# A change to a kernel

A Trainium2 kernel in Tile for eight cores. Each change is traced through the code before it is run; then its result is given, and at the end why.

## The inputs

From the reference program:

~~~python
D_MODEL = 1024
BATCH = 1
SEQ = 2048
DEPTH = 1
HG_HEADS = 8
HG_DK = 128
HG_DV = D_MODEL // HG_HEADS
HG_CHUNK = 64
RET_HEADS = 8
RET_DV = D_MODEL // RET_HEADS
RET_DK = RET_DV // 2
RET_CHUNK = 128
ROPE_BASE = 10000.0
EPS = 1e-6
HG_Q = HG_HEADS * HG_DK
HG_V = HG_HEADS * HG_DV
RET_Q = RET_HEADS * RET_DK
RET_V = RET_HEADS * RET_DV
SPLITS = [HG_Q, HG_Q, HG_V, HG_V, RET_Q, RET_Q, RET_V, RET_V, D_MODEL, D_MODEL]
D_IN = sum(SPLITS)
kernel_name = "hybrid_hgrn2_retention_gated_block"
_drawn_inputs = setup_float32
def setup_float32(seed: int = 0) -> dict:
    key = jax.random.key(0)
    ks = jax.random.split(key, 12)
    f32 = jnp.float32
    x = jax.random.normal(ks[0], (BATCH, SEQ, D_MODEL), f32)
    c = jax.random.normal(ks[1], (BATCH, D_MODEL), f32)
    norm_g = 1.0 + 0.05 * jax.random.normal(ks[2], (DEPTH, D_MODEL), f32)
    w_ada = 0.5 * D_MODEL ** -0.5 * jax.random.normal(ks[3], (DEPTH, D_MODEL, 3 * D_MODEL), f32)
    b_ada = 0.02 * jax.random.normal(ks[4], (DEPTH, 3 * D_MODEL), f32)
    w_in = D_MODEL ** -0.5 * jax.random.normal(ks[5], (DEPTH, D_MODEL, D_IN), f32)
    hg_lb_logits = 0.5 * jax.random.normal(ks[6], (DEPTH + 1, HG_Q), f32)
    hg_norm_g = 1.0 + 0.05 * jax.random.normal(ks[7], (DEPTH, HG_V), f32)
    ret_norm_g = 1.0 + 0.05 * jax.random.normal(ks[8], (DEPTH, RET_V), f32)
    w_out = D_MODEL ** -0.5 * jax.random.normal(ks[9], (DEPTH, D_MODEL, D_MODEL), f32)
    final_g = 1.0 + 0.05 * jax.random.normal(ks[10], (D_MODEL,), f32)
    return {"x": x, "c": c, "norm_g": norm_g, "w_ada": w_ada, "b_ada": b_ada,
            "w_in": w_in, "hg_lb_logits": hg_lb_logits, "hg_norm_g": hg_norm_g,
            "ret_norm_g": ret_norm_g, "w_out": w_out, "final_g": final_g}
def setup_float32(seed=0):
    import zlib
    import numpy as np
    out = dict(_drawn_inputs(seed))
    spreads = {}
    factors = {'norm_g': 4.096, 'b_ada': 3.833, 'hg_lb_logits': 8.0, 'hg_norm_g': 8.0, 'ret_norm_g': 8.0}
    for name, (base, spread) in spreads.items():
        noise = np.random.default_rng([zlib.crc32(name.encode()), seed]).standard_normal(out[name].shape)
        drawn = base * np.exp(spread * noise) if base else spread * noise
        out[name] = __import__('jax').numpy.asarray(drawn.astype(out[name].dtype))
    for name, factor in factors.items():
        out[name] = (out[name] * factor).astype(out[name].dtype)
    return out
def setup_inputs():
    return {k: jnp.asarray(v).astype(jnp.bfloat16) for k, v in setup_float32(0).items()}
~~~

## The kernel

This version passes the check below.

~~~python
import numpy as np
import ml_dtypes
import concourse.bass as bass
from concourse import mybir
BF = mybir.dt.bfloat16
F32 = mybir.dt.float32
U16 = mybir.dt.uint16
A = mybir.AluOpType
AF = mybir.ActivationFunctionType
D, L, P = 1024, 2048, 128
NB, CB = 4, 4
EPS = 1e-6
GROUP = [list(range(8))]
LEVELS = (1, 2, 4, 8, 16, 32, 64)
def input_shard_spec():
    return {"c": (None, ("core_a", "core_b", "hbm")), "w_ada": (None, ("core_a", "core_b", "hbm"), None)}
def _tables():
    pos = np.arange(L, dtype=np.float64)
    inv = 1.0 / (10000.0 ** np.linspace(0.0, 1.0, 32))
    ang = pos[:, None] * inv[None, :]
    cs = np.stack([np.cos(ang), np.sin(ang)])
    cs = cs.reshape(2, 16, P, 32).transpose(2, 0, 1, 3)
    rot = np.zeros((8, P, 2, 16, 2, 32))
    gam = np.zeros((8, P, 1), np.float32)
    i = np.arange(P, dtype=np.float64)
    for h in range(8):
        g = 1.0 - 2.0 ** (-5.0 - h)
        rot[h, :, :, :, 0, :] = cs * (g ** (i + 1))[:, None, None, None]
        rot[h, :, :, :, 1, :] = cs * (g ** -(i + 1) * 64.0 ** -0.5)[:, None, None, None]
        gam[h] = g ** 128
    s = np.arange(P)[:, None]
    masks = np.zeros((P, 7 * 64 + P + P), np.uint16)
    for li, c in enumerate(LEVELS):
        t = np.array([u for u in range(P) if (u // c) % 2 == 1])[None, :]
        masks[:, li * 64:(li + 1) * 64] = (s // (2 * c) == t // (2 * c)) & ((s // c) % 2 == 0)
    masks[:, 448:448 + P] = np.eye(P)
    masks[:, 448 + P:] = s <= np.arange(P)[None, :]
    return (rot.reshape(8, P, 2048).astype(ml_dtypes.bfloat16), gam, masks,
            np.eye(P).astype(ml_dtypes.bfloat16))
def kernel(tc, ins, outs):
    nc = tc.nc
    ET = mybir.EngineType
    with tc.manual_schedule(engines={ET.PE, ET.DVE, ET.Activation, ET.Pool, ET.SP}):
        _kernel(tc, nc, ins, outs[0])
def _kernel(tc, nc, ins, out):
    V, S, G, T = nc.vector, nc.scalar, nc.gpsimd, nc.tensor
    rot_np, gam_np, mask_np, eye_np = _tables()
    rot_d = nc.inline_tensor(rot_np, name="rot_tab")
    gam_d = nc.inline_tensor(gam_np, name="gam_tab")
    mask_d = nc.inline_tensor(mask_np, name="mask_tab")
    eye_d = nc.inline_tensor(eye_np, name="eye_tab")
    with tc.sbuf_pool(name="const", bufs=1) as cp, \
            tc.sbuf_pool(name="work", bufs=2) as wp, \
            tc.psum_pool(name="psum", bufs=2) as pp:
        def ptile(tag, shape=(P, 512), dt=F32, bufs=2):
            return pp.tile(list(shape), dt, tag=tag, name=tag, bufs=bufs)
        def const(name, shape, dt=BF):
            return cp.tile(list(shape), dt, name=name)
        eye = const("eye", [P, P])
        rows = const("rows", [42, P])
        xt = [const(f"xt{j}", [P, D]) for j in range(2)]
        wada = const("wada", [P, 3 * D])
        W = const("W", [P, 8, 1152])
        wout = const("wout", [P, 8, D])
        rot = const("rot", [P, 2, 16, 64])
        gam = const("gam", [P, 1], F32)
        masks = const("masks", [P, 704], U16)
        gnrm = const("gnrm", [P, 2, P])
        fing = const("fing", [P, D])
        mhalf = const("mhalf", [P, 16], F32)
        ones = const("ones", [P, P])
        warm = const("warm", [P, 512])
        mall = const("mall", [P, 8, 16], F32)
        gall = const("gall", [P, 8, 8], F32)
        hTp = [const(f"hTp{j}", [P, 2, 8, 8, 64]) for j in range(2)]
        hT = [hTp[b // 2][:, b % 2] for b in range(NB)]
        mrecv = [const(f"mrecv{j}", [P, 8, P]) for j in range(2)]
        orecv = [const(f"orecv{j}", [P, 8, D]) for j in range(2)]
        csl32 = const("csl32", [P, 3], F32)
        csl = const("csl", [P, 1])
        ccol = const("ccol", [P, 1])
        S.dma_start(out=ccol[:], in_=ins["c"].rearrange("o p -> p o"))
        V.memset(mhalf[:], -0.5)
        S.activation(csl32[:, 2:3], mhalf[:, 0:1], AF.Sigmoid)
        S.dma_start(out=wada[:, 0:2048], in_=ins["w_ada"][0, :, 0:2048])
        pid = nc.sync.partition_id()
        SP = nc.sync
        def load_x(j, h):
            SP.dma_start(out=xt[j][64 * h:64 * h + 64, :],
                         in_=ins["x"][0, bass.ds(pid * 64 + 512 * (2 * j + h), 64), :])
        wi = ins["w_in"][0].rearrange("(k p) n -> p k n", p=P)
        def loadw(dst, src, n):
            SP.dma_start(out=W[:, :, dst:dst + n], in_=wi[:, :, bass.ds(pid * n + src, n)])
        def hold(ap):
            V.memset(ap, 0.0)
        load_x(0, 0)
        load_x(0, 1)
        SP.dma_start(out=eye[:], in_=eye_d[:, :])
        loadw(128, 1024, 128)
        SP.dma_start(out=rows[0:24, :], in_=ins["b_ada"].rearrange("o (k p) -> (o k) p", p=P))
        SP.dma_start(out=rows[24:32, :], in_=ins["norm_g"].rearrange("o (k p) -> (o k) p", p=P))
        SP.dma_start(out=rows[32:34, :], in_=ins["hg_lb_logits"][:, bass.ds(pid * 128, 128)])
        SP.dma_start(out=rows[34:42, :], in_=ins["final_g"].rearrange("(k p) -> k p", p=P))
        loadw(0, 0, 128)
        loadw(256, 2048, 128)
        SP.dma_start(out=wada[:, 2048:3072], in_=ins["w_ada"][0, :, 2048:3072])
        V.memset(warm[:], 0.0)
        V.memset(ones[:], 1.0)
        def dummy(n):
            pw = ptile("st", bufs=1)
            for _ in range(n):
                T.matmul(pw[:], ones[:], warm[:], start=True, stop=True)
        dummy(8)
        S.activation(csl32[:, 0:1], ccol[:], AF.Sigmoid)
        V.tensor_tensor(csl[:], ccol[:], csl32[:, 0:1], A.mult)
        mpart = const("mpart", [P, 24], F32)
        amod = const("amod", [P, 24], F32)
        gate = const("gate", [P, D])
        snd = [const(f"snd{b}", [P, 8, 64]) for b in range(NB)]
        xsq = const("xsq", [P, D])
        xn = [const(f"xn{j}", [P, D]) for j in range(2)]
        xr = const("xr", [P, 8], F32)
        pt = ptile("tr", (P, 1024), BF, 1)
        cc_box = tc.collective(replica_groups=GROUP, sems=15, stream="all",
                               shared_outs=[mall[:], gall[:]] + hT + [t[:] for t in mrecv] + [t[:] for t in orecv])
        cc = cc_box.__enter__()
        def bcast(i, dst, src, pat, kw="repeat"):
            inc = cc.remote_dma_broadcast_einops(dst, src, remote_sem=cc.sems[i], **{kw: pat})
            cc.wait_inc(cc.sems[i], inc, acquire=[dst])
        RP, HP, AP_ = "R p f -> S p R f", "R p k f -> S p k R f", "R p S f -> S p R f"
        pm = ptile("proj")
        for n in range(16):
            T.matmul(pm[:, n:n + 1], wada[:, 128 * n:128 * n + 128], csl[:], start=True, stop=True)
        V.tensor_copy(mpart[:, 0:16], pm[:, 0:16])
        dummy(9)
        bcast(0, mall[:], mpart[:, 0:16], RP)
        def xnorm(j):
            S.activation(xsq[:, 0:640], xt[j][:, 0:640], AF.Square, accum_out=xr[:, 4 * j:4 * j + 1])
            V.tensor_tensor(xsq[:, 640:1024], xt[j][:, 640:1024], xt[j][:, 640:1024], A.mult)
            V.tensor_reduce(xr[:, 4 * j + 1:4 * j + 2], xsq[:, 640:1024], mybir.AxisListType.X, A.add)
        def xscale(j):
            G.tensor_tensor(xr[:, 4 * j + 2:4 * j + 3], xr[:, 4 * j:4 * j + 1], xr[:, 4 * j + 1:4 * j + 2], A.add)
            G.tensor_scalar(xr[:, 4 * j + 2:4 * j + 3], xr[:, 4 * j + 2:4 * j + 3], 1.0 / D, EPS, A.mult, A.add)
            G.tensor_tensor(xr[:, 4 * j + 3:4 * j + 4], xr[:, 4 * j + 2:4 * j + 3], mhalf[:, 0:1], A.pow)
        def xmul(j):
            for h in range(2):
                V.tensor_scalar(xn[j][:, 512 * h:512 * h + 512], xt[j][:, 512 * h:512 * h + 512], xr[:, 4 * j + 3:4 * j + 4], None, A.mult)
        def xtrans(j):
            res = []
            for g in range(2):
                px = ptile("lev", (P, 512), BF)
                for k in range(4):
                    T.transpose(px[:, 128 * k:128 * k + 128], xn[j][:, 512 * g + 128 * k:512 * g + 128 * k + 128], eye[:])
                res.append(px[:].rearrange("p (k h i) -> p k h i", k=4, h=2))
            return res
        cols = const("cols", [P, 42], F32)
        lb = const("lb", [P, 4], F32)
        xnorm(0)
        xscale(0)
        T.transpose(pt[:, 0:42], rows[:], eye[0:42, 0:42])
        V.tensor_copy(cols[:], pt[:, 0:42])
        xmul(0)
        px0 = xtrans(0)
        V.tensor_copy(snd[0][:, 0:4], px0[0][:, :, 0, :])
        bcast(1, hT[0][:, 0:4], snd[0][:, 0:4], HP)
        S.copy(snd[0][:, 4:8], px0[1][:, :, 0, :])
        bcast(2, hT[0][:, 4:8], snd[0][:, 4:8], HP)
        V.tensor_reduce(amod[:, 0:16], mall[:].rearrange("p r f -> p f r"), mybir.AxisListType.X, A.add)
        V.tensor_tensor(amod[:, 0:16], amod[:, 0:16], cols[:, 0:16], A.add)
        V.scalar_tensor_tensor(amod[:, 8:16], amod[:, 8:16], 1.0, cols[:, 24:32], A.add, A.mult)
        for g in range(2):
            S.copy(snd[1][:, 4 * g:4 * g + 4], px0[g][:, :, 1, :])
        hold(W[0:1, 0, 384:385])
        loadw(384, 4096, 64)
        loadw(448, 4608, 64)
        loadw(512, 5120, 128)
        load_x(1, 0)
        load_x(1, 1)
        SP.dma_start(out=masks[:], in_=mask_d[:, :])
        V.tensor_tensor(lb[:, 0:1], cols[:, 32:33], cols[:, 33:34], A.subtract)
        S.activation(lb[:, 1:2], lb[:, 0:1], AF.Sigmoid)
        S.activation(lb[:, 2:3], lb[:, 0:1], AF.Sigmoid, scale=-1.0)
        G.tensor_scalar(lb[:, 3:4], lb[:, 2:3], -1.0, None, A.mult)
        pmg = ptile("o")
        for n in range(8):
            T.matmul(pmg[:, n:n + 1], wada[:, 2048 + 128 * n:2176 + 128 * n], csl[:], start=True, stop=True)
        dummy(8)
        def half(c):
            return slice(64 * (c % 2), 64 * (c % 2) + 64)
        Rbs = [const(f"Rbs{i}", [P, CB, P]) for i in range(2)]
        kTp = const("kTp", [P, CB, P])
        G.memset(kTp[:], 0.0)
        for i in range(2):
            G.memset(Rbs[i][:], 0.0)
        Asb = [const(f"Asb{i}", [P, CB, P]) for i in range(2)]
        qkr = [const(f"qkr{i}", [P, 2, 2, 2, 64]) for i in range(2)]
        for i in range(2):
            G.memset(Asb[i][:], 0.0)
        ofin = [const(f"ofin{j}", [P, D]) for j in range(2)]
        pending = []
        hooks = {}
        def defer(n, fn):
            pending.append([n, fn])
        def tick():
            for it in pending:
                it[0] -= 1
            ready = [it for it in pending if it[0] <= 0]
            pending[:] = [it for it in pending if it[0] > 0]
            for _, fn in ready:
                fn()
        def flush():
            while pending:
                tick()
        st = [dict() for _ in range(NB)]
        def projT(b, col):
            ps = ptile("proj")
            o4 = ps[:].rearrange("p (r i c) -> p c r i", r=2, c=CB)
            for k in range(8):
                T.matmul(o4, W[:, k, col:col + 128],
                         hT[b][:, k].rearrange("p (c r) i -> p c r i", r=2), start=(k == 0), stop=(k == 7))
                if k == 3:
                    tick()
                    yield None
            tick()
            yield ps
        def projN(b, c, lo, hi):
            ps = ptile("proj")
            for k in range(8):
                T.matmul(ps[:, 0:hi - lo], hT[b][:, k].rearrange("p r i -> p (r i)")[:, 128 * c:128 * c + 128],
                         W[:, k, lo:hi], start=(k == 0), stop=(k == 7))
                if k == 3:
                    tick()
                    yield None
            tick()
            yield ps
        def gen_qf(b):
            d = st[b]
            for ps in projT(b, 128):
                if ps is None:
                    yield
            sg = wp.tile([P, 512], F32, name="sg", bufs=1)
            S.activation(sg[:], ps[:], AF.Sigmoid)
            d["f"] = f = wp.tile([P, P, CB], F32, name="f")
            d["kk"] = kk = wp.tile([P, P, CB], BF, name="kk")
            d["Tf"] = Tf = [f[:]]
            d["Tb"] = Tb = []
            G.tensor_scalar(f[:].rearrange("p t c -> p (t c)"), sg[:], lb[:, 2:3], lb[:, 1:2], A.mult, A.add)
            n = P
            for _ in range(7):
                n //= 2
                tf = wp.tile([P, n, CB], F32, name=f"tf{n}", bufs=(2 if n == 1 else 1))
                pr = Tf[-1].rearrange("p (n two) c -> p n two c", two=2)
                G.tensor_tensor(tf[:], pr[:, :, 0, :], pr[:, :, 1, :], A.mult)
                Tf.append(tf[:])
            defer(1, lambda: V.tensor_scalar(kk[:].rearrange("p t c -> p (t c)"), sg[:], lb[:, 3:4], lb[:, 2:3], A.mult, A.add))
            def tbcopy(i):
                def go():
                    tb = wp.tile([P, P >> i, CB], BF, name=f"tb{P >> i}")
                    S.copy(tb[:], Tf[i])
                    Tb.append(tb[:])
                return go
            for i in range(7):
                defer(2 + i, tbcopy(i))
            yield
            for ps in projT(b, 0):
                if ps is None:
                    yield
            sq = wp.tile([P, 512], BF, name="sq", bufs=1)
            S.activation(sq[:], ps[:], AF.Sigmoid)
            d["q"] = q = wp.tile([P, P, CB], BF, name="q")
            defer(1, lambda: V.tensor_tensor(q[:].rearrange("p t c -> p (t c)"), ps[:], sq[:], A.mult))
            yield
        def gen_v(b):
            d = st[b]
            d["vv"] = vv = wp.tile([P, CB, 384], BF, name="vv")
            m1 = wp.tile([P, CB, 2, 2, 32], BF, name="m1", bufs=1)
            m2 = wp.tile([P, CB, 2, 2, 32], BF, name="m2", bufs=1)
            qkr_ = qkr[b % 2]
            qk = vv[:, :, 128:256].rearrange("p c (a h d) -> p c a h d", a=2, h=2)
            def rotary(c0):
                cc = slice(c0, c0 + 2)
                for hh in range(2):
                    cs = [rot[:, w, CB * b + c0:CB * b + c0 + 2, :].rearrange("p c (a d) -> p c a d", a=2) for w in range(2)]
                    G.tensor_tensor(m1[:, cc, :, hh, :], qk[:, cc, :, hh, :], cs[0], A.mult)
                    G.tensor_tensor(m2[:, cc, :, hh, :], qk[:, cc, :, hh, :], cs[1], A.mult)
                rv_ = qkr_[:, c0 // 2].rearrange("p a c (h d) -> p c a h d", h=2)
                G.tensor_tensor(rv_[:, :, :, 0, :], m1[:, cc, :, 0, :], m2[:, cc, :, 1, :], A.subtract)
                G.tensor_tensor(rv_[:, :, :, 1, :], m1[:, cc, :, 1, :], m2[:, cc, :, 0, :], A.add)
            for c in range(CB):
                for ps in projN(b, c, 256, 640):
                    if ps is None:
                        yield
                S.copy(vv[:, c, :], ps[:, 0:384])
                if c % 2:
                    rotary(c - 1)
                yield
        def gen_g(b):
            d = st[b]
            sz = wp.tile([P, CB, 512], BF, name="sz", bufs=1)
            zz = wp.tile([P, CB, 256], BF, name="zz", bufs=1)
            d["gg"] = gg = wp.tile([P, CB, 256], BF, name="gg")
            def mult_z(c, ps):
                return lambda: V.tensor_tensor(zz[:, c, :], ps[:, 0:256], sz[:, c, 0:256], A.mult)
            def mult_g(c):
                cc = slice(c - 1, c + 1)
                return lambda: V.tensor_tensor(gg[:, cc], zz[:, cc], sz[:, cc, 256:512], A.mult)
            for c in range(CB):
                for ps in projN(b, c, 640, 1152):
                    if ps is None:
                        yield
                S.activation(sz[:, c, :], ps[:], AF.Sigmoid)
                defer(1, mult_z(c, ps))
                if c % 2:
                    cc = slice(c - 1, c + 1)
                    G.tensor_tensor(sz[:, cc, 256:512], sz[:, cc, 256:512],
                                    gnrm[:].rearrange("p a e -> p (a e)").unsqueeze(1).to_broadcast([P, 2, 256]), A.mult)
                    defer(3, mult_g(c))
                yield
        def gen_att(b):
            d = st[b]
            q, kk, Tf, Tb, vv = d["q"], d["kk"], d["Tf"], d["Tb"], d["vv"]
            qf = q[:].rearrange("p t c -> p (t c)")
            Ab = Asb[b % 2]
            qkr_ = qkr[b % 2]
            qT = wp.tile([P, 2, P], BF, name="qT", bufs=1)
            sc = wp.tile([P, CB, P], BF, name="sc", bufs=1)
            kt = wp.tile([P, CB, P], BF, name="kt", bufs=1)
            def ret_t():
                pq = ptile("tr", (P, 1024), BF, 1)
                for g in range(4):
                    T.transpose(pq[:, 128 * g:128 * g + 128], qkr_[:, g // 2, g % 2].rearrange("p c d -> p (c d)"), eye[:])
                pv = pq[:, 0:512].rearrange("p (n a t) -> p a n t", n=2, a=2)
                S.copy(qT[:], pv[:, 0])
                for c in range(2):
                    S.copy(kTp[half(c)].rearrange("p (n two) t -> p two n t", two=2)[:, c], pv[half(c), 1])
            def ret_s():
                pscr = ptile("lev")
                for c in range(CB):
                    T.matmul(pscr[:, 128 * c:128 * c + 128], kTp[:, c, :], qT[:, c // 2, :], start=True, stop=True)
                V.tensor_tensor(sc[:], pscr[:].rearrange("p (c t) -> p c t", c=CB),
                                masks[:, 576:704].unsqueeze(1).to_broadcast([P, CB, P]), A.mult)
            def ret_u():
                pst = ptile("st", bufs=1)
                for c in range(CB):
                    T.matmul(pst[half(c), 128 * c:128 * c + 128], qkr_[:, c // 2, 1, c % 2, :], vv[:, c, 256:384], start=True, stop=True)
                d["R"] = Rn = wp.tile([P, CB, P], F32, name="Rn")
                d["Rb"] = Rb = Rbs[b % 2]
                for c in range(CB):
                    prev = Rn[half(c), c - 1] if c else (st[b - 1]["R"][half(c), CB - 1] if b else None)
                    new = pst[half(c), 128 * c:128 * c + 128]
                    if prev is None:
                        V.tensor_copy(Rn[half(c + 1), 0], new)
                    else:
                        V.scalar_tensor_tensor(Rn[half(c + 1), c], prev, gam[half(c)], new, A.mult, A.add)
                for c in range(2):
                    S.activation(Rb[half(c + 1)].rearrange("p (n two) t -> p two n t", two=2)[:, c],
                                 Rn[half(c + 1)].rearrange("p (n two) t -> p two n t", two=2)[:, c], AF.Copy, scale=gam[half(c + 1)])
            def intra(lhs, vo):
                po = ptile("o")
                for c in range(CB):
                    T.matmul(po[:, 128 * c:128 * c + 128], lhs(c), vv[:, c, vo:vo + 128], start=(c == 0), stop=False,
                             skip_group_check=True)
                return po
            def inter(po, lhs, key):
                for c in range(CB):
                    if b or c:
                        T.matmul(po[:, 128 * c:128 * c + 128], lhs(c), d[key][:, c - 1] if c else st[b - 1][key][:, CB - 1],
                                 start=False, stop=(c == CB - 1), skip_group_check=True)
            def norms(a, po, step=CB):
                for c0 in range(0, CB, step):
                    cs = slice(c0, c0 + step)
                    for c in range(c0, c0 + step):
                        S.activation(junk[:], po[:, 128 * c:128 * c + 128], AF.Square, accum_out=ss[:, a, c:c + 1])
                    G.tensor_scalar(ss[:, a, cs], ss[:, a, cs], 1.0 / P, EPS, A.mult, A.add)
                    G.tensor_tensor(rs[:, a, cs], ss[:, a, cs], mhalf[:, 0:step], A.pow)
            def gated(a, po):
                for c in range(CB):
                    V.scalar_tensor_tensor(m_[:, a, c, :], po[:, 128 * c:128 * c + 128], rs[:, a, c:c + 1],
                                           d["gg"][:, c, 128 * a:128 * a + 128], A.mult, A.mult)
            ss = wp.tile([P, 2, CB], F32, name="ss")
            rs = wp.tile([P, 2, CB], F32, name="rs")
            junk = wp.tile([P, P], BF, name="junk")
            m_ = wp.tile([P, 2, CB, P], BF, name="m_")
            pd = ptile("lev")
            for c in range(CB):
                T.matmul(pd[:, 128 * c:128 * c + 128], kk[:, :, c], q[:, :, c], start=True, stop=True)
            V.tensor_tensor(qf, qf, Tb[0].rearrange("p t c -> p (t c)"), A.mult)
            V.copy_predicated(Ab[:], masks[:, 448:576].unsqueeze(1).to_broadcast([P, CB, P]),
                              pd[:].rearrange("p (c t) -> p c t", c=CB))
            yield 1
            if b:
                send_m(b - 1)
            for li, c2 in enumerate(LEVELS):
                qv = q[:].rearrange("p (n two w) c -> p n two w c", two=2, w=c2)
                kv = kk[:].rearrange("p (n two w) c -> p n two w c", two=2, w=c2)
                nb = 64 // c2
                pl_ = ptile("lev")
                for c in range(CB):
                    T.matmul(pl_[:, 64 * c:64 * c + 64].rearrange("p (n w) -> p n w", w=c2),
                             kk[:, :, c], qv[:, :, 1, :, c], start=True, stop=True)
                tbv = Tb[li].rearrange("p (n two) c -> p n two c", two=2)
                for dst, src in ((qv[:, :, 1], tbv[:, :, 0, :]), (kv[:, :, 0], tbv[:, :, 1, :])):
                    V.tensor_tensor(dst, dst, src.unsqueeze(2).to_broadcast([P, nb, c2, CB]), A.mult)
                Av = Ab[:].rearrange("p c (n two w) -> p c n two w", two=2, w=c2)
                if c2 == 64 or c2 == 1:
                    ov = Av[:, :, 0, 1, :] if c2 == 64 else Av[:, :, :, 1, 0]
                    V.copy_predicated(ov, masks[:, 64 * li:64 * li + 64].unsqueeze(1).to_broadcast([P, CB, 64]),
                                      pl_[:, 0:256].rearrange("p (c t) -> p c t", c=CB))
                else:
                    V.copy_predicated(
                        Av[:, :, :, 1, :],
                        masks[:, 64 * li:64 * li + 64].rearrange("p (n w) -> p n w", w=c2).unsqueeze(1).to_broadcast([P, CB, nb, c2]),
                        pl_[:, 0:256].rearrange("p (c n w) -> p c n w", c=CB, w=c2))
                yield 1
                if li == 2:
                    ret_t()
                    yield 0.5
                if li == 3:
                    ret_s()
                    yield 0.5
                if li == 4:
                    ret_u()
                    yield 1.5
                if li == 6:
                    poB = intra(lambda c: sc[:, c, :], 256)
                    inter(poB, lambda c: qT[:, c // 2, :], "Rb")
                    norms(1, poB)
                    yield 0.5
            pk = ptile("tr", (P, 1024), BF, 1)
            for c in range(CB):
                T.transpose(pk[:, 128 * c:128 * c + 128], kk[:, :, c], eye[:])
            S.copy(kt[:].rearrange("p c d -> p (c d)"), pk[:, 0:512])
            yield 1.5
            pst = ptile("st", bufs=1)
            for c in range(CB):
                T.matmul(pst[:, 128 * c:128 * c + 128], kt[:, c, :], vv[:, c, 0:128], start=True, stop=True)
            d["S"] = Sn = wp.tile([P, CB, P], F32, name="Sn")
            d["Sb"] = Sb = wp.tile([P, CB, P], BF, name="Sb")
            for c in range(CB - (b == NB - 1)):
                prev = Sn[:, c - 1] if c else (st[b - 1]["S"][:, CB - 1] if b else None)
                if prev is None:
                    V.tensor_copy(Sn[:, 0], pst[:, 0:128])
                else:
                    V.scalar_tensor_tensor(Sn[:, c], prev, Tf[7][:, 0, c:c + 1], pst[:, 128 * c:128 * c + 128], A.mult, A.add)
            S.copy(Sb[:, 0:CB - 1], Sn[:, 0:CB - 1])
            if b < NB - 1:
                S.copy(Sb[:, CB - 1], Sn[:, CB - 1])
            yield 1
            poA = intra(lambda c: Ab[:, c, :], 0)
            yield 1.5
            inter(poA, lambda c: q[:, :, c], "Sb")
            norms(0, poA, 2)
            if b == NB - 1:
                hooks["norms"]()
            yield 1
            if b == NB - 1:
                flush()
            gated(1, poB)
            yield 1.5
            for h in range(2):
                for c in (2 * h, 2 * h + 1):
                    V.scalar_tensor_tensor(m_[:, 0, c, :], poA[:, 128 * c:128 * c + 128], rs[:, 0, c:c + 1],
                                           d["gg"][:, c, 0:128], A.mult, A.mult)
                V.tensor_tensor(m_[:, 0, 2 * h:2 * h + 2], m_[:, 0, 2 * h:2 * h + 2], m_[:, 1, 2 * h:2 * h + 2], A.add)
            d["m_"] = m_
            if b == NB - 1:
                yield 1.5
                send_m(b)
        def send_m(b):
            m_ = st[b]["m_"]
            pmt = ptile("tr", (P, 1024), BF, 1)
            mT = wp.tile([P, 512], BF, name="mT")
            for c in range(CB):
                T.transpose(pmt[:, 128 * c:128 * c + 128], m_[:, 0, c, :], eye[:])
            S.copy(mT[:], pmt[:, 0:512])
            if b == NB - 1:
                hooks["trans"]()
            mdst = mrecv[b // 2][:, :, 64 * (b % 2):64 * (b % 2) + 64]
            bcast(7 + b, mdst, mT[:].rearrange("p (s f) -> p s f", s=8), AP_, "rearrange")
            if b == NB - 1:
                hooks["sent"]()
        def fin_state(blocks, sem):
            j = blocks[0] // 2
            lo, hi = 64 * (blocks[0] % 2), 64 * (blocks[-1] % 2) + 64
            return dict(j=j, lo=lo, hi=hi, blocks=blocks, sem=sem, of=ofin[j], orv=orecv[j][lo:hi],
                        fs=wp.tile([P, 4], F32, name="fs", bufs=3), py=[None, None])
        def fin_mm(F):
            j, hi = F["j"], F["hi"]
            for hh in range(2):
                F["py"][hh] = py = ptile("proj")
                T.matmul(py[0:hi], eye[:, 0:hi], xt[j][:, 512 * hh:512 * hh + 512], start=True, stop=False)
                for k in range(8):
                    T.matmul(py[0:hi], mrecv[j][:, k, 0:hi], wout[:, k, 512 * hh:512 * hh + 512], start=False, stop=(k == 7))
                    if k == 3:
                        tick()
                        yield None
                tick()
                yield hh
        def fin_sq(F, hh):
            lo, hi = F["lo"], F["hi"]
            junk = wp.tile([P, 512], BF, name="fj", bufs=1)
            S.activation(junk[lo:hi], F["py"][hh][lo:hi], AF.Square, accum_out=F["fs"][lo:hi, hh:hh + 1])
        def fin_rstd(F, E):
            lo, hi, fs = F["lo"], F["hi"], F["fs"]
            E.tensor_tensor(fs[lo:hi, 2:3], fs[lo:hi, 0:1], fs[lo:hi, 1:2], A.add)
            E.tensor_scalar(fs[lo:hi, 2:3], fs[lo:hi, 2:3], 1.0 / D, EPS, A.mult, A.add)
            G.tensor_tensor(fs[lo:hi, 3:4], fs[lo:hi, 2:3], mhalf[lo:hi, 0:1], A.pow)
        def fin_send(F):
            lo, hi, j = F["lo"], F["hi"], F["j"]
            bcast(F["sem"], F["orv"], F["of"][lo:hi], RP)
            for b in F["blocks"]:
                SP.dma_start(out=out[0, 512 * b:512 * b + 512, :].rearrange("(r i) d -> i r d", i=64),
                             in_=orecv[j][64 * (b % 2):64 * (b % 2) + 64, :, :])
        class FinT:
            def __init__(self, b):
                self.b, self.lo = b, 64 * (b % 2)
                self.of, self.orv = ofin[1][self.lo:self.lo + 64], orecv[1][self.lo:self.lo + 64]
                self.fs = wp.tile([P, 2], F32, name="fsT")
            def resid(self):
                lo = self.lo
                self.py = ptile("proj")
                for n in range(8):
                    T.matmul(self.py[:, 64 * n:64 * n + 64], xt[1][lo:lo + 64, 128 * n:128 * n + 128], eye[lo:lo + 64, lo:lo + 64],
                             start=(n == 0), stop=False, skip_group_check=True)
            def mm(self, n):
                for k in range(8):
                    T.matmul(self.py[:, 64 * n:64 * n + 64], wout[:, k, 128 * n:128 * n + 128],
                             mrecv[1][:, k, self.lo:self.lo + 64], start=False, stop=(k == 7), skip_group_check=True)
            def evict(self):
                self.sq = wp.tile([P, 8, 64], BF, name="sqT", bufs=1)
                self.yg = wp.tile([P, 8, 64], BF, name="ygT", bufs=1)
                S.activation(self.sq[:].rearrange("p n t -> p (n t)"), self.py[:], AF.Square)
                V.tensor_tensor(self.yg[:], self.py[:].rearrange("p (n t) -> p n t", n=8),
                                cols[:, 34:42].unsqueeze(2).to_broadcast([P, 8, 64]), A.mult)
            def rstd(self):
                ps = ptile("st", bufs=1)
                for n in range(8):
                    T.matmul(ps[self.lo:self.lo + 64, 0:1], self.sq[:, n, :], ones[:, 0:1], start=(n == 0), stop=(n == 7))
                V.tensor_scalar(self.fs[self.lo:self.lo + 64, 0:1], ps[self.lo:self.lo + 64, 0:1], 1.0 / D, EPS, A.mult, A.add)
                G.tensor_tensor(self.fs[self.lo:self.lo + 64, 1:2], self.fs[self.lo:self.lo + 64, 0:1], mhalf[self.lo:self.lo + 64, 0:1], A.pow)
            def trans(self):
                self.pt = ptile("tr", (P, 1024), BF, 1)
                for n in range(8):
                    T.transpose(self.pt[self.lo:self.lo + 64, 128 * n:128 * n + 128], self.yg[:, n, :], eye[:])
            def scale(self):
                V.tensor_scalar(self.of[:, 0:512], self.pt[self.lo:self.lo + 64, 0:512], self.fs[self.lo:self.lo + 64, 1:2], None, A.mult)
                S.activation(self.of[:, 512:1024], self.pt[self.lo:self.lo + 64, 512:1024], AF.Copy, scale=self.fs[self.lo:self.lo + 64, 1:2])
            def send(self, sem, lo=0, hi=D):
                bcast(sem, self.orv[:, :, lo:hi], self.of[:, lo:hi], RP)
            def store(self, lo=0, hi=D):
                SP.dma_start(out=out[0, 512 * self.b:512 * self.b + 512, lo:hi].rearrange("(r i) d -> i r d", i=64),
                             in_=self.orv[:, :, lo:hi])
        def gen_finT(F):
            F.resid()
            for n in range(8):
                F.mm(n)
                if n % 2:
                    tick()
                    yield
            F.evict()
            defer(2, F.rstd)
            defer(2, F.trans)
            defer(3, lambda: (F.scale(), F.send(12), F.store()))
        def gen_fin_early(blocks, sem):
            F = fin_state(blocks, sem)
            lo, hi, of = F["lo"], F["hi"], F["of"]
            yb = wp.tile([P, D], F32, name="yb", bufs=1)
            for hh in fin_mm(F):
                if hh is not None:
                    fin_sq(F, hh)
                    S.copy(yb[lo:hi, 512 * hh:512 * hh + 512], F["py"][hh][lo:hi])
                yield
            fin_rstd(F, G)
            def scale(hh):
                cs = slice(512 * hh, 512 * hh + 512)
                return lambda: S.activation(of[lo:hi, cs], yb[lo:hi, cs], AF.Copy, scale=F["fs"][lo:hi, 3:4])
            def finish():
                V.tensor_tensor(of[lo:hi], of[lo:hi], fing[lo:hi], A.mult)
                fin_send(F)
            defer(2, scale(0))
            defer(2, scale(1))
            defer(3, finish)
        def run(*gens):
            for g in gens:
                for _ in g:
                    pass
            flush()
        def chain(*gens):
            for g in gens:
                yield from g
        def merge(a, b, scale=1.0):
            acc = 0.5
            for w in a:
                acc += w * scale
                if acc < 1.0:
                    tick()
                while acc >= 1.0:
                    if next(b, tick) is tick:
                        tick()
                    acc -= 1.0
            for _ in b:
                pass
            flush()
        for k in range(8):
            if k % 3 == 2:
                S.activation(hT[0][:, k], hT[0][:, k], AF.Identity, bias=amod[:, k:k + 1], scale=amod[:, 8 + k:9 + k])
            else:
                V.tensor_scalar(hT[0][:, k], hT[0][:, k], amod[:, 8 + k:9 + k], amod[:, k:k + 1], A.mult, A.add)
        def affine(b):
            for k in range(8):
                V.tensor_scalar(snd[b][:, k, :], snd[b][:, k, :], amod[:, 8 + k:9 + k], amod[:, k:k + 1], A.mult, A.add)
            bcast(b + 2, hT[b], snd[b][:], HP)
        affine(1)
        hold(W[0:1, 0, 640:641])
        SP.dma_start(out=rot[:].rearrange("p a b c -> p (a b c)"), in_=rot_d[bass.ds(pid, 1), :, :].rearrange("o p f -> (o p) f"))
        SP.dma_start(out=gam[:], in_=gam_d[bass.ds(pid, 1), :, :].rearrange("o p f -> (o p) f"))
        loadw(640, 3072, 128)
        loadw(768, 6144, 128)
        loadw(896, 7168, 128)
        loadw(1024, 8192, 128)
        SP.dma_start(out=gnrm[:, 0, :], in_=ins["hg_norm_g"][:, bass.ds(pid * 128, 128)].to_broadcast([P, P]))
        SP.dma_start(out=gnrm[:, 1, :], in_=ins["ret_norm_g"][:, bass.ds(pid * 128, 128)].to_broadcast([P, P]))
        SP.dma_start(out=wout[:], in_=ins["w_out"][0].rearrange("(k p) n -> p k n", p=P))
        SP.dma_start(out=fing[:], in_=ins["final_g"].rearrange("(o n) -> o n", o=1).to_broadcast([P, D]))
        V.tensor_copy(mpart[:, 16:24], pmg[:, 0:8])
        bcast(6, gall[:], mpart[:, 16:24], RP)
        def gen_x1():
            yield
            yield
            yield
            xnorm(1)
            xscale(1)
            yield
            yield
            yield
            V.tensor_reduce(amod[:, 16:24], gall[:].rearrange("p r f -> p f r"), mybir.AxisListType.X, A.add)
            V.tensor_tensor(amod[:, 16:24], amod[:, 16:24], cols[:, 16:24], A.add)
            xmul(1)
            yield
            yield
            px1 = xtrans(1)
            for g in range(2):
                for h in range(2):
                    S.copy(snd[2 + h][:, 4 * g:4 * g + 4], px1[g][:, :, h, :])
            yield
            yield
            affine(2)
            affine(3)
        def gen_gate():
            yield
            dg = xsq[:].rearrange("p (k e) -> p k e", k=8)
            for k in range(8):
                V.tensor_scalar(dg[:, k], eye[:], amod[:, 16 + k:17 + k], None, A.mult)
            yield
            yield
            yield
            for h in range(2):
                pg = ptile("o")
                for k in range(4):
                    T.matmul(pg[:, 128 * k:128 * k + 128], ones[:], dg[:, 4 * h + k], start=True, stop=True)
                S.copy(gate[:, 512 * h:512 * h + 512], pg[:])
        def both(a, b):
            for _ in a:
                next(b, None)
                yield
            for _ in b:
                yield
        run(both(chain(gen_qf(0), gen_v(0)), gen_x1()))
        def gen_wout():
            for k in range(8):
                V.tensor_tensor(wout[:, k, :], wout[:, k, :], gate[:], A.mult)
                yield
                yield
        merge(gen_att(0), both(chain(gen_qf(1), gen_g(0), gen_v(1)), gen_gate()), 1.03)
        merge(gen_att(1), both(chain(gen_qf(2), gen_g(1), gen_v(2)), gen_wout()), 1.03)
        merge(gen_att(2), chain(gen_qf(3), gen_g(2), gen_fin_early([0, 1], 11), gen_v(3)), 1.25)
        F2, F3 = FinT(2), FinT(3)
        hooks["norms"] = lambda: dummy(12)
        hooks["trans"] = lambda: dummy(5)
        hooks["sent"] = lambda: None
        merge(gen_att(3), chain(gen_g(3), gen_finT(F2)), 0.9)
        F3.resid()
        for n in range(8):
            F3.mm(n)
        F3.evict()
        F3.rstd()
        F3.trans()
        F3.scale()
        for hh in range(2):
            F3.send(13 + hh, 512 * hh, 512 * hh + 512)
        for hh in range(2):
            F3.store(512 * hh, 512 * hh + 512)
        cc_box.__exit__(None, None, None)
~~~

## The check

Each version is built for the chip and then run in the instruction-level simulator with its race detector on. The run must end, and the outputs must be finite and agree with the reference within bounds. A version can fail by a data race, a semaphore race, a deadlock, NaN or inf, wrong values, a read of memory that it has not written, or a refusal by the build. The simulator fills memory that was never written with NaN and refuses most reads of bytes that still belong to an earlier tile. Tile gives a tile its slot at its first write; tiles of one tag take their slots in the order in which the code first writes them, while other ready work may be reordered; a deadlock over slots is found when the kernel is built. The race detector takes semaphore waits and drains, with what follows from them, as order. Queue order serves between TensorE's matmuls and transposes, except in the row-tile case below; on another engine it does not order a compute instruction's write after an earlier compute instruction's read, whatever the distance. It also counts as data races, when nothing orders them, two engines on one PSUM bank and 32-partition quadrant, reads included; two matmuls from different row tiles of one tiling mode into one bank and quadrant; and two Pool instructions in which different Q7 cores both read or both write the same 16 partitions, the cores being counted from each operand's start partition. A wait on an engine's compute instruction covers its earlier compute instructions. Most reads of SBUF or PSUM bytes last written under another tensor's name are refused, padding included.

## Change 1, to the kernel above

~~~diff
--- before.py
+++ after.py
@@ -198,7 +198,6 @@
             G.memset(Asb[i][:], 0.0)
         ofin = [const(f"ofin{j}", [P, D]) for j in range(2)]
         pending = []
-        hooks = {}
         def defer(n, fn):
             pending.append([n, fn])
         def tick():
@@ -305,6 +304,10 @@
                 cc = slice(c - 1, c + 1)
                 return lambda: V.tensor_tensor(gg[:, cc], zz[:, cc], sz[:, cc, 256:512], A.mult)
             for c in range(CB):
+                if b == NB - 1 and c == 3:
+                    flush()
+                    gated(b, 0)
+                    defer(2, lambda: trans_m(b, 0))
                 for ps in projN(b, c, 640, 1152):
                     if ps is None:
                         yield
@@ -318,7 +321,7 @@
                 yield
         def gen_att(b):
             d = st[b]
-            q, kk, Tf, Tb, vv = d["q"], d["kk"], d["Tf"], d["Tb"], d["vv"]
+            q, kk, Tf, Tb = d["q"], d["kk"], d["Tf"], d["Tb"]
             qf = q[:].rearrange("p t c -> p (t c)")
             Ab = Asb[b % 2]
             qkr_ = qkr[b % 2]
@@ -342,7 +345,7 @@
             def ret_u():
                 pst = ptile("st", bufs=1)
                 for c in range(CB):
-                    T.matmul(pst[half(c), 128 * c:128 * c + 128], qkr_[:, c // 2, 1, c % 2, :], vv[:, c, 256:384], start=True, stop=True)
+                    T.matmul(pst[half(c), 128 * c:128 * c + 128], qkr_[:, c // 2, 1, c % 2, :], d["vv"][:, c, 256:384], start=True, stop=True)
                 d["R"] = Rn = wp.tile([P, CB, P], F32, name="Rn")
                 d["Rb"] = Rb = Rbs[b % 2]
                 for c in range(CB):
@@ -358,7 +361,7 @@
             def intra(lhs, vo):
                 po = ptile("o")
                 for c in range(CB):
-                    T.matmul(po[:, 128 * c:128 * c + 128], lhs(c), vv[:, c, vo:vo + 128], start=(c == 0), stop=False,
+                    T.matmul(po[:, 128 * c:128 * c + 128], lhs(c), d["vv"][:, c, vo:vo + 128], start=(c == 0), stop=False,
                              skip_group_check=True)
                 return po
             def inter(po, lhs, key):
@@ -373,14 +376,10 @@
                         S.activation(junk[:], po[:, 128 * c:128 * c + 128], AF.Square, accum_out=ss[:, a, c:c + 1])
                     G.tensor_scalar(ss[:, a, cs], ss[:, a, cs], 1.0 / P, EPS, A.mult, A.add)
                     G.tensor_tensor(rs[:, a, cs], ss[:, a, cs], mhalf[:, 0:step], A.pow)
-            def gated(a, po):
-                for c in range(CB):
-                    V.scalar_tensor_tensor(m_[:, a, c, :], po[:, 128 * c:128 * c + 128], rs[:, a, c:c + 1],
-                                           d["gg"][:, c, 128 * a:128 * a + 128], A.mult, A.mult)
             ss = wp.tile([P, 2, CB], F32, name="ss")
-            rs = wp.tile([P, 2, CB], F32, name="rs")
+            d["rs"] = rs = wp.tile([P, 2, CB], F32, name="rs")
             junk = wp.tile([P, P], BF, name="junk")
-            m_ = wp.tile([P, 2, CB, P], BF, name="m_")
+            d["m_"] = wp.tile([P, 2, CB, P], BF, name="m_")
             pd = ptile("lev")
             for c in range(CB):
                 T.matmul(pd[:, 128 * c:128 * c + 128], kk[:, :, c], q[:, :, c], start=True, stop=True)
@@ -388,8 +387,6 @@
             V.copy_predicated(Ab[:], masks[:, 448:576].unsqueeze(1).to_broadcast([P, CB, P]),
                               pd[:].rearrange("p (c t) -> p c t", c=CB))
             yield 1
-            if b:
-                send_m(b - 1)
             for li, c2 in enumerate(LEVELS):
                 qv = q[:].rearrange("p (n two w) c -> p n two w c", two=2, w=c2)
                 kv = kk[:].rearrange("p (n two w) c -> p n two w c", two=2, w=c2)
@@ -412,28 +409,21 @@
                         masks[:, 64 * li:64 * li + 64].rearrange("p (n w) -> p n w", w=c2).unsqueeze(1).to_broadcast([P, CB, nb, c2]),
                         pl_[:, 0:256].rearrange("p (c n w) -> p c n w", c=CB, w=c2))
                 yield 1
-                if li == 2:
-                    ret_t()
-                    yield 0.5
-                if li == 3:
-                    ret_s()
-                    yield 0.5
-                if li == 4:
-                    ret_u()
-                    yield 1.5
-                if li == 6:
-                    poB = intra(lambda c: sc[:, c, :], 256)
-                    inter(poB, lambda c: qT[:, c // 2, :], "Rb")
-                    norms(1, poB)
-                    yield 0.5
+                if b and li < 3:
+                    if li < 2:
+                        gated(b - 1, li)
+                    else:
+                        send_m(b - 1)
             pk = ptile("tr", (P, 1024), BF, 1)
             for c in range(CB):
                 T.transpose(pk[:, 128 * c:128 * c + 128], kk[:, :, c], eye[:])
             S.copy(kt[:].rearrange("p c d -> p (c d)"), pk[:, 0:512])
-            yield 1.5
+            yield 1
+            ret_t()
+            yield 1
             pst = ptile("st", bufs=1)
             for c in range(CB):
-                T.matmul(pst[:, 128 * c:128 * c + 128], kt[:, c, :], vv[:, c, 0:128], start=True, stop=True)
+                T.matmul(pst[:, 128 * c:128 * c + 128], kt[:, c, :], d["vv"][:, c, 0:128], start=True, stop=True)
             d["S"] = Sn = wp.tile([P, CB, P], F32, name="Sn")
             d["Sb"] = Sb = wp.tile([P, CB, P], BF, name="Sb")
             for c in range(CB - (b == NB - 1)):
@@ -447,38 +437,41 @@
                 S.copy(Sb[:, CB - 1], Sn[:, CB - 1])
             yield 1
             poA = intra(lambda c: Ab[:, c, :], 0)
+            ret_s()
             yield 1.5
             inter(poA, lambda c: q[:, :, c], "Sb")
+            ret_u()
+            yield 1
             norms(0, poA, 2)
-            if b == NB - 1:
-                hooks["norms"]()
             yield 1
-            if b == NB - 1:
-                flush()
-            gated(1, poB)
-            yield 1.5
+            poB = intra(lambda c: sc[:, c, :], 256)
+            yield 0.5
+            inter(poB, lambda c: qT[:, c // 2, :], "Rb")
+            norms(1, poB, 2)
+            yield 1
+            d["po"] = (poA, poB)
+        def gated(b, h):
+            d = st[b]
+            m_ = d["m_"]
+            for a in range(2):
+                for c in (2 * h, 2 * h + 1):
+                    V.scalar_tensor_tensor(m_[:, a, c, :], d["po"][a][:, 128 * c:128 * c + 128], d["rs"][:, a, c:c + 1],
+                                           d["gg"][:, c, 128 * a:128 * a + 128], A.mult, A.mult)
+            V.tensor_tensor(m_[:, 0, 2 * h:2 * h + 2], m_[:, 0, 2 * h:2 * h + 2], m_[:, 1, 2 * h:2 * h + 2], A.add)
+        def trans_m(b, h):
+            d = st[b]
+            if h == 0:
+                d["pmt"] = ptile("tr", (P, 1024), BF, 1)
+                d["mT"] = wp.tile([P, 512], BF, name="mT")
+            for c in (2 * h, 2 * h + 1):
+                T.transpose(d["pmt"][:, 128 * c:128 * c + 128], d["m_"][:, 0, c, :], eye[:])
+            S.copy(d["mT"][:, 256 * h:256 * h + 256], d["pmt"][:, 256 * h:256 * h + 256])
+        def send_m(b):
             for h in range(2):
-                for c in (2 * h, 2 * h + 1):
-                    V.scalar_tensor_tensor(m_[:, 0, c, :], poA[:, 128 * c:128 * c + 128], rs[:, 0, c:c + 1],
-                                           d["gg"][:, c, 0:128], A.mult, A.mult)
-                V.tensor_tensor(m_[:, 0, 2 * h:2 * h + 2], m_[:, 0, 2 * h:2 * h + 2], m_[:, 1, 2 * h:2 * h + 2], A.add)
-            d["m_"] = m_
-            if b == NB - 1:
-                yield 1.5
-                send_m(b)
-        def send_m(b):
-            m_ = st[b]["m_"]
-            pmt = ptile("tr", (P, 1024), BF, 1)
-            mT = wp.tile([P, 512], BF, name="mT")
-            for c in range(CB):
-                T.transpose(pmt[:, 128 * c:128 * c + 128], m_[:, 0, c, :], eye[:])
-            S.copy(mT[:], pmt[:, 0:512])
-            if b == NB - 1:
-                hooks["trans"]()
+                if b < NB - 1 or h:
+                    trans_m(b, h)
             mdst = mrecv[b // 2][:, :, 64 * (b % 2):64 * (b % 2) + 64]
-            bcast(7 + b, mdst, mT[:].rearrange("p (s f) -> p s f", s=8), AP_, "rearrange")
-            if b == NB - 1:
-                hooks["sent"]()
+            bcast(7 + b, mdst, st[b]["mT"][:].rearrange("p (s f) -> p s f", s=8), AP_, "rearrange")
         def fin_state(blocks, sem):
             j = blocks[0] // 2
             lo, hi = 64 * (blocks[0] % 2), 64 * (blocks[-1] % 2) + 64
@@ -665,20 +658,21 @@
                 yield
             for _ in b:
                 yield
-        run(both(chain(gen_qf(0), gen_v(0)), gen_x1()))
+        run(gen_qf(0))
         def gen_wout():
             for k in range(8):
                 V.tensor_tensor(wout[:, k, :], wout[:, k, :], gate[:], A.mult)
                 yield
                 yield
-        merge(gen_att(0), both(chain(gen_qf(1), gen_g(0), gen_v(1)), gen_gate()), 1.03)
-        merge(gen_att(1), both(chain(gen_qf(2), gen_g(1), gen_v(2)), gen_wout()), 1.03)
-        merge(gen_att(2), chain(gen_qf(3), gen_g(2), gen_fin_early([0, 1], 11), gen_v(3)), 1.25)
+        merge(gen_att(0), both(both(chain(gen_v(0), gen_qf(1), gen_g(0)), gen_x1()), gen_gate()), 1.25)
+        merge(gen_att(1), both(chain(gen_v(1), gen_qf(2), gen_g(1)), gen_wout()), 1.25)
+        merge(gen_att(2), chain(gen_v(2), gen_qf(3), gen_fin_early([0, 1], 11), gen_g(2)), 1.5)
         F2, F3 = FinT(2), FinT(3)
-        hooks["norms"] = lambda: dummy(12)
-        hooks["trans"] = lambda: dummy(5)
-        hooks["sent"] = lambda: None
-        merge(gen_att(3), chain(gen_g(3), gen_finT(F2)), 0.9)
+        merge(gen_att(3), chain(gen_v(3), gen_finT(F2), gen_g(3)), 1.1)
+        gated(3, 1)
+        dummy(8)
+        send_m(3)
+        dummy(6)
         F3.resid()
         for n in range(8):
             F3.mm(n)
~~~

### Trace

1. Hunks in order.
- `hooks = {}` and all its uses go.
- `gen_g` gains a block for b = 3, c = 3: `flush()`, `gated(b, 0)`, deferred `trans_m(b, 0)`.
- `gen_att` reads `d["vv"]` late. `rs` and `m_` go into `d`.
- `ret_t`, `ret_s`, `ret_u` and `poB` move behind the levels (tags "tr", "lev", "st", "o"). `gated` for block b-1 and `send_m(b - 1)` move into levels 0, 1 and 2 of block b.
- `gated`, `trans_m` and `send_m` become outer functions.
- The schedule changes: `run(gen_qf(0))` alone, then `merge(gen_att(0), both(both(chain(gen_v(0), gen_qf(1), gen_g(0)), gen_x1()), gen_gate()), 1.25)`, then reordered merges for blocks 1 to 3, then `gated(3, 1)`, `dummy(8)`, `send_m(3)`, `dummy(6)`.

2. Names. Do the removed hooks leave a caller behind? All four call sites, in `gen_att` and the old `send_m`, are deleted as well. `gen_g` names `gated` and `trans_m`, which are defined later in `_kernel`, but its body runs only in the merges, after the definitions. This closes.

3. Is `d["vv"]` present when block 0 first needs it? `gen_v` takes two trips per c, one at k = 3 and one at its end, so 8 trips in all. `merge` starts at acc = 0.5 and adds 1.25 per unit yield. Before `ret_t`, `gen_att` has yielded 1 + 7 + 1 = 9 units, so 11.75 and 11 trips. Trip 8 ended `S.copy(vv[:, 3, :], ...)` and `rotary(2)`. Both `vv` and `qkr[0]` are therefore written before `ret_t` and before the `pst` matmuls.

4. Trips in total for block 0. The yields sum to 8 + 1 + 1 + 1 + 1.5 + 1 + 1 + 0.5 + 1 = 16, times 1.25 gives 20. The chain has 8 + 4 + 8 = 20. These agree, and `flush()` ends the merge, so all of `gg` of block 0 and the `Tb` list of block 1 are written before `gen_att(1)`.

5. `gen_x1` and `gen_gate` formerly ran one after the other: `gen_x1` in the first `run`, `gen_gate` in the first merge. Now they step together. Does the gate still find its operand? Outer `both` takes one trip of the inner `both`, then `next(b, None)` on `gen_gate`. The inner one takes one trip of the chain and one of `gen_x1`. So at trip n the order is chain n, x1 n, gate n.

6. Trips of `gen_x1`: 1, 2 and 3 only reach its three leading yields. Trip 4 does `xnorm(1)` and `xscale(1)`. Trips 5 and 6 only yield. Trip 7 does `V.tensor_reduce(amod[:, 16:24], gall[:]...)`, the add of `cols[:, 16:24]`, and `xmul(1)`. Trip 9 does `xtrans(1)`. Trip 11 does the two affines.

7. Trips of `gen_gate`: trip 1 reaches its first yield. Trip 2 runs `V.tensor_scalar(dg[:, k], eye[:], amod[:, 16 + k:17 + k], None, A.mult)` for k = 0..7. Trips 3 and 4 yield. Trip 5 runs the matmuls on `dg` and `S.copy(gate[...], pg[:])`.

8. In time: after the first yield of `gen_att(0)` acc = 1.75, one trip; after level 0 acc = 2.0, trips 2 and 3. So trip 2 comes after level 0, while x1 is at its second bare yield.

9. Who has written `amod[:, 16:24]` by then? `amod` is one tile of the const pool, [P, 24]. Its earlier writes are the reduce, the add and the `scalar_tensor_tensor`, which reach `amod[:, 0:16]` and `amod[:, 8:16]`. Columns 16 to 23 are written only by the two lines of trip 7. `bcast(6, gall[:], ...)` fills `gall`, not `amod`. Both the read of trip 2 and the write of trip 7 are Vector instructions, and the read is issued first, so the later write cannot supply it. The eight reads take bytes that nothing has written.

10. Does anything let the read move behind the write? Dependencies follow the order in which the code writes the accesses, and the kernel is in `manual_schedule` for all five engines. The later write is a write after this read, so it waits for the read. No schedule repairs this.

11. What follows from it if the read were let through? `dg` is `xsq[:].rearrange(...)`. NaN columns times `eye` put NaN in `xsq` on trip 2. On trip 4 `xnorm(1)` overwrites `xsq[:, 0:640]` and `xsq[:, 640:1024]` with squares of x. On trip 5 the matmuls sum those squares, so `gate` would be finite and wrong, and `gen_wout` would multiply `wout` by it. So there are two faults in one pairing: the operand is unwritten, and the scratch is overwritten before it is read. The first is met earlier.

12. The remaining places. The two "lev" tiles of `xtrans(1)` are copied in the same trip; level tiles are likewise consumed by `copy_predicated` before the yield. Tag "o": `poA` and `poB` of block b stay live until `gated(b, 0)` and `gated(b, 1)` in levels 0 and 1 of block b+1, and the next `poA` is written after level 6, so two slots serve. The `pg` tiles of the gate come at trip 5, ahead of `poA` of block 0.

13. `rs` and `gg` have two slots each. `rs` of block b+1 is first written in `norms(0, poA, 2)` of that block, after the gating of block b. `send_m(b - 1)` at level 2 follows both halves of `gated`.

14. Block 3: the yields give 16 × 1.1 + 0.5 = 18.1, 18 trips. The chain has 8 of `gen_v`, 4 of `gen_finT` and 6 of `gen_g`, which ends c = 2. `gen_att(3)` then runs on from its last yield and sets `d["po"]`, and only then does trip 19 enter c = 3 and call `gated(3, 0)`. `trans_m(3, 0)` is deferred by 2 and done by the closing flush, before `send_m(3)` asks for half 1. No missing key.

15. Step 14 has a narrow margin: a nineteenth trip inside the loop would have found no `d["po"]`. At 18.1 it does not happen.

16. Weighing. The tag and key changes hold as traced. The fault certain on every schedule is the read of `amod[:, 16:24]` at trip 2 of `gen_gate`, five trips before its only writer. The wrong `gate` from the overwritten `xsq` ranks behind it, as does the NaN that the fill would put into `dg`. The forecast is a refusal over memory that was never written, met early in the first merge.

Verdict before the run: it reads memory that it has not written, or goes out of bounds (chance of passing: 2 in 100).

### Result

The version read memory that it had not written, or went out of bounds.

~~~text
concourse.bass_interp.WorkerFailure: Worker process crashed during simulation: 1 (exit code 1), 2 (exit code 1), 3 (exit code 1), 4 (exit code 1), 5 (exit code 1), 6 (exit code 1), 7 (exit code 1), 8 (exit code 1)
Worker 1 raised RuntimeError: Attempt to read data for sbuf tensor amod_162 (id: 33) accessed memory that's uninitialized
(The other workers' errors are in this exception's `raised`, and on stderr.)
~~~

## Trying a fix

Step 9 found it: the uninitialized `amod_162` is `amod`, whose columns 16 to 23 `gen_gate` reads on trip 2, before trip 7 of `gen_x1`. The new pairing set it off. Starting `dg` on trip 8 also cures step 11's overwritten `xsq`, and keeps `pg` ahead of `poA`.

~~~diff
--- before.py
+++ after.py
@@ -641,5 +641,6 @@
             affine(3)
         def gen_gate():
-            yield
+            for _ in range(7):
+                yield
             dg = xsq[:].rearrange("p (k e) -> p k e", k=8)
             for k in range(8):
~~~

Seven leading yields put the `dg` writes on trip 8, after `xnorm(1)` on trip 4 and the `amod` sum on trip 7. The matmuls and `gate` copies fall on trip 11, before `ret_t`; `poA` follows trip 14, so both slots of tag "o" are free for `pg`. `gen_wout` still runs one merge later. The remaining risk is a fault elsewhere in the reordered merges that the early stop hid; the trip counts show none. Chance of passing: 85 in 100.

The patched version passed the check.

The run confirms that with `dg` written on trip 8 the whole kernel passes the check; the patched version was not run on a chip. The patch cures the fault and keeps the new merges. It gives up only the gate's early trips beside `gen_x1`. Six leading yields would do by the code, since `gen_x1` steps first in each trip and finishes the sum on trip 7.

## Why change 1 failed

The deciding rule comes from the check: most reads of bytes that nothing has written are refused, this Vector read of `amod` among them, whatever is written to them afterwards. In the kernel before the change these lines were safe because `gen_x1()` ran to its end in the first `run`, before the merge that held `gen_gate()`.

By the code a chip would be harmed (not run): `gate` would be sums of squares of x, and `gen_wout` would multiply `wout` by it.

The trace in hindsight. The forecast was right, for the right cause. Steps 5 to 9 decided it. Step 1 is false in "`gated`, `trans_m` and `send_m` become outer functions": only `gated` moves out of `gen_att`; `send_m` already stood beside it, and `trans_m` is new. Step 2 is false in "All four call sites": there are three, `hooks["norms"]()`, `hooks["trans"]()` and `hooks["sent"]()`. Step 14 is false in "done by the closing flush": `defer(2, ...)` is followed by two ticks inside `projN(3, 3, 640, 1152)`, so `trans_m(3, 0)` runs at the second of them. None of these touches the cause. The overwritten `xsq` of step 11 was never run by itself: the patched version moves both the `amod` reads and the `dg` writes, so its pass does not test the two apart.

To carry over. When two generators that used to run one after the other are stepped together, number their trips and check that each tile slice one reads, and each scratch tile they share, is written in the right trip of the other.
